# A change to a kernel

A Trainium2 kernel in raw Bass. Each change is traced through the code before it is run; then its result is given, and at the end why.

## The inputs

From the reference program:

~~~python
D_MODEL = 1024
BATCH = 1
SEQ = 256
DEPTH = 2
CHUNK = 64
Q_BLOCK = 128
HEAD_DIM = 64
ROPE_DIM = HEAD_DIM // 4
ROPE_THETA = 500000.0
RMS_EPS = 1e-6
A_HEADS = D_MODEL // (2 * HEAD_DIM)
A_WIDTH = A_HEADS * HEAD_DIM
B_HEADS = D_MODEL // (4 * HEAD_DIM)
B_QK_WIDTH = B_HEADS * 2 * HEAD_DIM
B_VDIM = 2 * HEAD_DIM
B_WIDTH = B_HEADS * B_VDIM
C_WIDTH = D_MODEL // 2
CONV_W = 3
D_HEADS = D_MODEL // (2 * HEAD_DIM)
D_WIDTH = D_HEADS * HEAD_DIM
D_LEFT_CHUNKS = 8
D_BAND = (D_LEFT_CHUNKS + 1) * CHUNK
REL_CLIP = 128
X_HEADS = 4
X_HEAD_DIM = D_MODEL // X_HEADS
N_MEM = 256
D_FF = 2816
N_EVEN = (DEPTH + 1) // 2
N_ODD = DEPTH // 2
EVEN_SIZES = (A_WIDTH, A_WIDTH, A_WIDTH, A_HEADS, B_QK_WIDTH, B_QK_WIDTH, B_WIDTH)
ODD_SIZES = (C_WIDTH, C_WIDTH, C_WIDTH, D_WIDTH, D_WIDTH, D_WIDTH)
EVEN_IN = 3 * A_WIDTH + A_HEADS + 2 * B_QK_WIDTH + B_WIDTH
ODD_IN = 3 * C_WIDTH + 3 * D_WIDTH
EVEN_MIX = A_WIDTH + B_WIDTH
ODD_MIX = C_WIDTH + D_WIDTH
RET_HEADS = 4
def setup_inputs(seed=0):
    out = dict(first_inputs(seed))
    for name, value in second_inputs(seed + 1).items():
        if name != "x":
            out[name + "_2"] = value
    return out
def setup_inputs(seed=0):
    import zlib
    import numpy as np
    out = dict(_drawn_inputs(seed))
    spreads = {}
    factors = {'odd_qk_gains': 8.0,
     'x_qk_gains': 4.244,
     'gla_b_a_2': 17.194,
     'ffn_post_norm_2': 2.785,
     'ffn_pre_norm_2': 3.062,
     'gla_w_a2_2': 2.703,
     'mix_norm_2': 2.764}
    for name, (base, spread) in spreads.items():
        noise = np.random.default_rng([zlib.crc32(name.encode()), seed]).standard_normal(out[name].shape)
        drawn = base * np.exp(spread * noise) if base else spread * noise
        out[name] = jnp.asarray(drawn.astype(out[name].dtype))
    for name, factor in factors.items():
        out[name] = (out[name] * factor).astype(out[name].dtype)
    return out
~~~

## The kernel

This version passes the check below. Parts that the changes do not touch are left out, as marked.

~~~python
from collections import namedtuple
from contextlib import ExitStack
import numpy as np
import concourse.bass as bass
from concourse import mybir
F32 = mybir.dt.float32
F32R = mybir.dt.float32r
I32 = mybir.dt.int32
ALU = mybir.AluOpType
ACT = mybir.ActivationFunctionType
AX = mybir.AxisListType
P = 128
T = 256
D = 1024
KB = D // P
FF = 2816
HB = FF // P
CW = 256
# ... lines 19 to 21 left out
GATE, UP, OTHER = range(3)
RING = 4
BANKS = 4
class Stages:
    pass
# ... lines 27 to 33 stand in the diff
        self.gen = 0
        self.fill = 0
        self.head = 0
        self.rot = 0
        self.att = 0
        self.pv = 0
        self.group = 0
        self.conv = 0
# ... lines 42 to 47 stand in the diff
    at, n = {}, 0
    for name, width in ([(f"ln{l}{j}", 8) for l in range(2) for j in range(5)]
                        + [("pre0", 8), ("pre1", 8), ("mix0", 8), ("mix1", 8), ("post0", 8), ("post1", 8), ("final", 8)]
                        + [("even", 4), ("odd", 2), ("subln", 1), ("x0", 4), ("x1", 4), ("conv", 12),
                           ("ba", 4), ("fb", 1)]):
        at[name] = n
        n += width
    return at, n
def plan_stream(io):
    loads, units, outs, lin = [], [], [], {}
    slot, holder = 0, [None] * RING
    def add(name, chunks, rows, mode, src, need, frees=lambda c: OTHER, width=CW, row0=0):
        nonlocal slot
        u0, o0, halves = len(units), len(outs), width // P
        for c, (w, col) in enumerate(chunks):
            if mode == "T" and slot % 2:
                slot = (slot + 1) % RING
            for k0 in range(row0, rows, 8):
                nk = min(8, rows - k0)
                loads.append((w[k0 * P:(k0 + nk) * P, col:col + width].rearrange("(k p) n -> p k n", p=P), nk, width))
                for half in range(halves):
                    out = o0 + halves * c + half
                    first, last = k0 == row0, k0 + nk == rows
                    if last:
                        outs.append((len(units), frees(c)))
                    i = len(units)
                    units.append(Unit(len(loads) - 1, half, k0, nk, first, last, out, mode, src,
                                      need if src != "hid" else HB * need + k0 + nk, slot, holder[slot],
                                      i + 2 if mode == "T" and half == 0 else i + 1))
                    holder[slot] = units[-1].held
                    slot = (slot + 1) % RING
        lin[name] = Linear(u0, len(units), o0, len(outs))
    def cols(w, c0, n):
        return [(w, c0 + c) for c in range(0, n, CW)]
    gen, fill = 0, 0
# ... lines 83 to 90 left out
    for n in range(2):
# ... lines 92 to 95 left out
        if n == 0:
            w, wo = io["even_w_in"][0], io["even_w_out"][0]
            project(w, ("aq", 0, 512), ("ak", 512, 512), ("av", 1024, 512))
            add("af", [(w, 1536)], KB, "F", "hn", gen, width=P)
            add("memk0", cols(kv, 0, D), KB, "F", "mn", fill)
            project(w, ("bq", 1544, 512), ("bk", 2056, 512), ("bv", 2568, 512))
        else:
            w, wo = io["odd_w_in"][0], io["odd_w_out"][0]
            project(w, ("dq", 1536, 512), ("dk", 2048, 512), ("dv", 2560, 512))
            add("memk1", cols(kv, 0, D), KB, "F", "mn", fill)
# ... lines 106 to 112 stand in the diff
        add(f"xo{n}a", cols(io["x_w_o"][n], 0, D), KB // 2, "F", "mn", fill)
        add(f"xo{n}b", cols(io["x_w_o"][n], 0, D), KB, "F", "mn", fill, row0=KB // 2)
        fill += 1
        ffn(2 * n + 1, fused(io["ffn2_w_in"][n]), io["ffn2_w_out"][n])
    for n in range(2):
# ... lines 118 to 120 left out
        if n == 0:
            w, wo = io["ab_w_in_2"][0], io["ab_w_out_2"][0]
            project(w, *((name, 512 * i, 512) for i, name in enumerate(("rq", "rk", "rv", "rg", "eq", "ek", "ev"))))
        else:
            w, wo = io["gla_w_in_2"][0], io["gla_w_out_2"][0]
# ... lines 126 to 132 stand in the diff
def build(nc, io, out):
    loads, units, outs, lin = plan_stream(io)
    GC, NG = gain_columns()
    freed, count = [], [0, 0, 0]
    for _, kind in outs:
        count[kind] += 1
# ... lines 139 to 145 left out
    with ExitStack() as ctx:
        def sb(name, shape, dt=F32):
            return ctx.enter_context(nc.sbuf_tensor(name, shape, dt))
        def sem(name):
            return ctx.enter_context(nc.semaphore(name))
# ... lines 151 to 160 left out
        t1 = sb("t1", [P, KB, T])
        t2 = sb("t2", [P, KB, T])
        keep = sb("keep", [P, 16, T])
        prob = sb("prob", [P, 3, 2, T])
# ... lines 165 to 176 left out
        work = sb("work", [P, 2 * HB, T])
        ident, ones, ones64, perm_rope, perm_ret = (mats[:, i, :] for i in range(5))
# ... lines 179 to 182 left out
        wide = ctx.enter_context(nc.psum_tensor("wide", [P, 4, 512], F32))
        raw_in = [sem(f"raw_in{i}") for i in range(RING)]
        w_hi_ready, w_lo_ready, unit_done = sem("w_hi_ready"), sem("w_lo_ready"), sem("unit_done")
        gate_evac, out_evac = sem("gate_evac"), sem("out_evac")
        hn_hi_ready, hn_lo_ready = sem("hn_hi_ready"), sem("hn_lo_ready")
        mn_hi_ready, mn_lo_ready = sem("mn_hi_ready"), sem("mn_lo_ready")
        silu_done, hid_mul, hid_hi_ready, hid_lo_ready = sem("silu_done"), sem("hid_mul"), sem("hid_hi_ready"), sem("hid_lo_ready")
        squares_added = sem("squares_added")
        squares, sums_done, std_done, normed = sem("squares"), sem("sums_done"), sem("std_done"), sem("normed")
        const_in, mats_in, mem_in, x_in = sem("const_in"), sem("mats_in"), sem("mem_in"), sem("x_in")
        dve_chain, act_chain, pool_chain = sem("dve_chain"), sem("act_chain"), sem("pool_chain")
        head_sq, head_sums, head_std, head_normed = sem("head_sq"), sem("head_sums"), sem("head_std"), sem("head_normed")
        rot_done, rot_added = sem("rot_done"), sem("rot_added")
        scores, biased, expd, probs, turned, turned_copied = (
            sem("scores"), sem("biased"), sem("expd"), sem("probs"), sem("turned"), sem("turned_copied"))
        attended, att_out = sem("attended"), sem("att_out")
        masks_in, pos_in, lam_in, wa_in, tables_in = (
            sem("masks_in"), sem("pos_in"), sem("lam_in"), sem("wa_in"), sem("tables_in"))
        gate_step = sem("gate_step")
        rope_step = sem("rope_step")
        lam_step = sem("lam_step")
        conv_done = sem("conv_done")
        ret_s, ret_p, ret_o, ret_copied = sem("ret_s"), sem("ret_p"), sem("ret_o"), sem("ret_copied")
# ... lines 206 to 211 stand in the diff
        band_in, band_turned, band_masked = sem("band_in"), sem("band_turned"), sem("band_masked")
        memk_out = work[:, 0:8, :]
        memv = work[:, 8:16, :].rearrange("p b t -> p (b t)").rearrange("p (i n) -> p i n", i=2)
        cat = keep[:, 0:8, :]
        def vals(a, nb):
            return work[:, a:a + nb, :].rearrange("p b t -> p (b t)").rearrange("p (i n) -> p i n", i=2)
# ... lines 218 to 223 left out
        causal, chunked = keep[:, 8:10, :], keep[:, 10:12, :]
        rope_c, rope_s = keep[:, 12:13, :], keep[:, 13:14, :]
        dil_bias = work[:, 4:6, :]
# ... lines 227 to 233 left out
        def half(a, h):
# ... lines 235 to 247 left out
        def order(s):
            c = Counts()
            def span(*names):
                return [i for name in names for i in range(lin[name].u0, lin[name].u1)]
            def project(*names):
                s.project(span(*names))
            def rms(gain=None):
                s.rms(c.norm, gain is not None and wants_column[c.gen - 1])
                c.norm += 1
            def residual(name, scale, gain):
                s.residual(c, name, scale, None if gain is None else GC[gain])
                c.gen += 1
# ... lines 260 to 266 stand in the diff
                c.pv += len(pvs)
                c.group += sum(1 for _, _, out in pvs if out)
            def mean(nb, per, gate, before=()):
                s.mean_norm(c, nb, per, gate, before)
                c.mean += 1
                c.meanb += nb
            def split_cat(a, b):
                s.cat_split(c, range(a, b))
            def rotate(src, perm, cs, sn, between=()):
                s.rotate(c, src, perm, cs, sn, between)
                c.rot += 4
# ... lines 278 to 280 left out
            for n in range(2):
# ... lines 282 to 284 left out
                c.fill += 1
                residual(f"down{2 * n}", 0.5, f"ln{n}1")
                rms("x")
                memk = span(f"memk{n}")
# ... lines 289 to 308 stand in the diff
                c.fill += 1
                residual(f"mixout{n}", 1.0, f"ln{n}2")
                s.cross_keys(c, n)
                rms("x")
                s.cross_attend(c, n, span(f"xq{n}"), span(f"xo{n}a"))
# ... lines 314 to 318 left out
            for n in range(2):
# ... lines 320 to 323 left out
                if n == 0:
                    project("rq", "rk")
                    rotate(work[:, 16:24, :], perm_ret, ret_c, ret_sn, span("rv"))
                    s.retention(span("rg"))
                    mean(4, 1, work[:, 24:28, :], span("eq"))
# ... lines 329 to 335 stand in the diff
                    s.gla_scores(span("gv"))
                    gr = span("gr")
                    s.gla_outputs(gr[0:4])
                    mean(8, 2, work[:, 24:32, :], gr[4:8])
                    split_cat(0, 8)
# ... lines 341 to 352 left out
        def wait_free(eng, o):
            if o >= BANKS:
                kind, n = freed[o - BANKS]
                eng.wait_ge((gate_evac, hid_mul, out_evac)[kind], n)
# ... lines 357 to 363 left out
        def next_of(weave, done, step, steps):
            n = len(weave) * (step + 1) // steps
            return n + 1 if n < len(weave) and units[weave[n]].mode == "T" and units[weave[n]].half else n
# ... lines 367 to 375 left out
        rsum = small[:, 22:28].rearrange("p (s q) -> p s q", s=3)
        rinv = small[:, 28:34].rearrange("p (s q) -> p s q", s=3)
        rinv_lam = small[:, 34:36]
        key_sq, key_sum, key_rstd = work[:, 24:32, :], work[:, 32:36, :], work[:, 36:40, :]
# ... lines 380 to 385 stand in the diff
        block = ctx.enter_context(nc.Block())
        @block.sync
        def _(sp):
            sp.dma_start(gains[:, :], io["gains"]).then_inc(const_in, 16)
            sp.dma_start(x[:, :, :], io["x"].rearrange("(k p) t -> p k t", p=P)).then_inc(x_in, 16)
            for r, (src, nk, width) in enumerate(loads):
                if r == 1:
                    sp.dma_start(mats[:, :, :], io["mats"]).then_inc(mats_in, 16)
                    sp.dma_start(colc[:, :], io["cols"]).then_inc(mats_in, 16)
                if r >= RING:
                    sp.wait_ge(w_lo_ready, last_of_load[r - RING] + 1)
                sp.dma_start(raw[:, r % RING, 0:nk, 0:width], src).then_inc(raw_in[r % RING], 16)
            for k in range(0, KB, 2):
                sp.wait_ge(normed, KB * MEM_NORMS + k + 2)
                sp.dma_start(out.rearrange("(k p) t -> p k t", p=P)[:, k:k + 2, :], t1[:, k:k + 2, :]).then_inc(final_out, 16)
            sp.wait_ge(final_out, 16 * KB // 2)
        @block.tensor
        def _(pe):
            s = Stages()
            state = Progress()
            def unit(i):
# ... lines 407 to 416 left out
                fresh = u.src != "hid" and (i == 0 or units[i - 1][8:10] + (units[i - 1].k0,) != u[8:10] + (u.k0,))
# ... lines 418 to 430 left out
                else:
# ... lines 432 to 434 left out
                    pair, t = u.slot - u.half, u.half
                    pe.wait_ge(w_hi_ready, i - u.half + 2)
                    pe.wait_ge(w_lo_ready, i - u.half + 2)
# ... lines 438 to 443 left out
                        mm = nc.tensor.matmul(bank, al, wh, start=False, stop=j == u.nk - 1)
                mm.then_inc(unit_done, 1)
                if state.sums is not None and u.src == "hn" and i >= BANKS - 1:
# ... lines 447 to 452 stand in the diff
            def sum_squares():
                i, column = state.sums
                state.sums = None
                pe.wait_ge(squares_added, 7 * (i + 1))
                mm = nc.tensor.matmul(wide[:, 0, 0:T], ones, t1[:, 0, :], start=True, stop=True)
# ... lines 458 to 470 left out
            def ffn_up(f, n, c, gain):
                l = lin[f"up{f}"]
                for j, i in enumerate(range(l.u0, l.u1)):
                    unit(i)
                    if n is not None and j == 11:
                        pe.wait_ge(squares_added, 7 * (c.norm + 1))
                        nc.tensor.matmul(wide[:, 1, 0:T], ones, t1[:, 0, :], start=True, stop=True).then_inc(sums_done, 1)
            def head_norm(c, src, nb, per, gain, before, after):
                take(before)
                pe.wait_ge(head_sq, c.head + 1)
# ... lines 481 to 486 left out
            def rotate(c, src, perm, cs, sn, between):
                if c.rot == 0:
                    pe.wait_ge(head_normed, c.head)
                else:
# ... lines 491 to 498 stand in the diff
            def attend(c, items, pvs, scale, between, final):
# ... lines 500 to 515 stand in the diff
                            o = wide[:, i % 2, T * t:T * t + T]
                            for e in range(len(q)):
                                mm = nc.tensor.matmul(o, q[e][:, P * t:P * t + P], k[e],
                                                      start=e == 0, stop=e == len(q) - 1 and gate is None)
                            if gate is not None:
# ... lines 521 to 524 left out
                    if i - 2 in pv_of:
                        n = pv_of[i - 2]
                        pe.wait_ge(probs, c.att + i - 1)
# ... lines 528 to 535 left out
                    if i - 3 in pv_of:
                        n = pv_of[i - 3]
                        pe.wait_ge(turned_copied, c.pv + n + 1)
                        if fresh and group:
                            pe.wait_ge(att_out, group)
                        for v, e, p0 in pvs[n][1]:
                            m = v.shape[2]
                            for kt in range(2):
                                mm = nc.tensor.matmul(wide[p0:p0 + m, 3, T * e:T * e + T], v[:, kt, :], probT[:, n % 2, kt, :],
                                                      start=kt == 0, stop=kt == 1)
# ... lines 546 to 554 stand in the diff
                    for b in range(2):
                        mm = nc.tensor.matmul(wide[:, 2 + b, :], ones, key_sum[:, 2 * b:2 * b + 2, :].rearrange("p b t -> p (b t)"),
                                              start=True, stop=True)
                    mm.then_inc(keys_sums, 1)
                def score(h):
# ... lines 560 to 562 left out
                    if h >= 2:
                        pe.wait_ge(biased, c.att + h - 1)
# ... lines 565 to 572 left out
                    if h >= 2:
                        pe.wait_ge(att_out, c.group + h - 1)
# ... lines 575 to 579 left out
                def turn(h):
                    pe.wait_ge(probs, c.att + h + 1)
# ... lines 582 to 588 left out
                def weigh(h):
                    pe.wait_ge(turned_copied, c.pv + h + 1)
                    pe.wait_ge(query_std, 4 * n + min(h + 2, 4))
                    if h:
                        pe.wait_ge(att_out, c.group + h)
# ... lines 594 to 621 left out
            def band_bias(c):
                pe.wait_ge(band_in, 16 * 9)
                pe.wait_ge(head_std, c.head)
                for h in range(8):
                    if h >= 4:
                        pe.wait_ge(band_masked, h - 3)
                    nc.tensor.matmul(wide[:, h % 4, :], reverse, band(h).rearrange("p q k -> p (q k)"), start=True, stop=True)\
# ... lines 629 to 639 stand in the diff
                            mm = nc.tensor.matmul(wide[:, h % 2, T * kt:T * kt + T], work[:, 20 + h, P * kt:P * kt + P],
                                                  work[:, 16 + h, :], start=True, stop=True)
                        mm.then_inc(ret_s, 1)
                    if h:
# ... lines 644 to 650 left out
                    upto = next_of(between, taken, h, 5)
                    take(between[taken:upto])
                    taken = upto
            def mean_norm(c, nb, per, gate, before):
                for step in range(2):
# ... lines 656 to 661 left out
                    src = cat if step == 0 else t1
# ... lines 663 to 726 left out
        def _(act):
            s = Stages()
            state = Progress()
            def link(ins):
                state.chain += 1
                ins.then_inc(act_chain, 1)
                act.wait_ge(act_chain, state.chain)
            def split_after(i):
                while state.split < len(units) and (units[state.split].free or 0) <= i + 1:
                    n, u = state.split, units[state.split]
                    act.wait_ge(raw_in[u.raw % RING], 16 * (u.raw // RING + 1))
                    if u.free is not None:
                        act.wait_ge(unit_done, u.free)
                    nc.scalar.activation(w_hi[:, u.slot, 0:u.nk, :], raw[:, u.raw % RING, 0:u.nk, P * u.half:P * u.half + P],
                                         ACT.Copy).then_inc(w_hi_ready, 1)
# ... lines 742 to 747 stand in the diff
            def logs():
                nc.scalar.preload_act_table_set("natural_log_exp_and_others")
            def rsqrt(out, mean_scale, sums, between):
                link(nc.scalar.activation(between, sums, ACT.Ln, scale=mean_scale, bias=eps_col))
                return nc.scalar.activation(out, between, ACT.Exp, scale=-0.5)
# ... lines 753 to 758 left out
            def square(k):
                nc.scalar.activation(t1[:, k, :], x[:, k, :], ACT.Square).then_inc(squares, 1)
            def first_fill(gain):
# ... lines 762 to 770 left out
                nc.scalar.activation(rope_s, hidf[:, 0:1, :], ACT.Sin).then_inc(rope_step, 1)
                nc.scalar.activation(hidf[:, 1:2, :], hidf[:, 0:1, :], ACT.Sin, scale=0.5).then_inc(rope_step, 1)
            def rms(i, column):
# ... lines 774 to 777 left out
                rsqrt(rstd[:, 0, :], 1.0 / D, wide[:, 0, 0:T], rstd[:, 1, :]).then_inc(std_done, 1)
# ... lines 779 to 793 left out
            def ffn_up(f, n, c, gain):
# ... lines 795 to 797 left out
                for ch in range(FF // CW):
# ... lines 799 to 807 left out
                    if n is not None and ch == 1:
                        act.wait_ge(mem_in, 16 * (n + 1))
                        for k in range(8):
                            nc.scalar.activation(t1[:, k, :], keep[:, k, :], ACT.Square).then_inc(squares, 1)
                    if n is not None and ch == 3:
                        act.wait_ge(sums_done, c.norm + 1)
                        rsqrt(t2[:, 0, :], 1.0 / D, wide[:, 1, 0:T], t2[:, 1, :]).then_inc(std_done, 1)
                        if c.fill:
                            act.wait_ge(unit_done, last_reader["mn", c.fill - 1] + 1)
                        for k in range(8):
                            act.wait_ge(normed, 8 * n + k + 1)
                            nc.scalar.activation(mn_hi[:, k, :], t1[:, k, :], ACT.Copy).then_inc(mn_hi_ready, 1)
            def cat_split(c, blocks):
                if c.group:
                    act.wait_ge(att_out, c.group)
                act.wait_ge(head_normed, c.head)
                if c.conv:
                    act.wait_ge(conv_done, 4 * c.conv)
                act.wait_ge(unit_done, last_reader["mn", c.fill - 1] + 1)
                for k in blocks:
                    if c.mean:
                        act.wait_ge(mean_normed, c.meanb - len(blocks) + k + 1)
                    cat_split_blocks([k])
            def cat_split_blocks(blocks):
                for k in blocks:
                    nc.scalar.activation(mn_hi[:, k, :], cat[:, k, :], ACT.Copy).then_inc(mn_hi_ready, 1)
            def head_norm(c, src, nb, per, gain, before, after):
                act.wait_ge(out_evac, state.evac)
                act.wait_ge(gate_step, 4)
                if c.group:
                    act.wait_ge(att_out, c.group)
                if c.head:
                    act.wait_ge(head_normed, c.head)
                nc.scalar.activation(t1[:, 0:nb, :], src, ACT.Square).then_inc(head_sq, 1)
                take(before)
                logs()
                act.wait_ge(head_sums, c.head + 1)
                o, i = t2[:, 0:nb, :].rearrange("p (b a) t -> p b (a t)", a=2), wide[:, 0:nb // 2, :]
# ... lines 846 to 855 stand in the diff
                        for qt in range(2):
                            p = prob[:, g % 3, qt, :]
                            e = nc.scalar.activation(p, p, ACT.Exp, bias=nmax[:, g % 3, qt:qt + 1],
                                                     accum_out=rsum[:, g % 3, qt:qt + 1])
                        e.then_inc(expd, 1)
                    if i - 2 in pv_of:
# ... lines 862 to 865 left out
                        nc.scalar.activation(probT[:, n % 2, :, :], wide[:, 2, :].rearrange("p (k q) -> p k q", k=2),
                                             ACT.Copy).then_inc(turned_copied, 1)
                    if final and i - 3 in pv_of and pvs[pv_of[i - 3]][2]:
# ... lines 869 to 877 stand in the diff
                def square_query(h):
                    act.wait_ge(out_evac, freed[units[xq[2 * h + 1]].out][1])
                    nc.scalar.activation(t1[:, 2 * h:2 * h + 2, :], work[:, 16 + 2 * h:18 + 2 * h, :], ACT.Square)\
# ... lines 881 to 889 left out
                def exponent(h):
# ... lines 891 to 896 left out
                    e.then_inc(expd, 1)
                def copy_turned(h):
# ... lines 899 to 901 left out
                    nc.scalar.activation(probT[:, h % 2, :, :], wide[:, 2, :].rearrange("p (k q) -> p k q", k=2),
                                         ACT.Copy).then_inc(turned_copied, 1)
                def high_out(h):
                    act.wait_ge(att_out, c.group + h + 1)
                    cat_split_blocks([2 * h, 2 * h + 1])
                act.wait_ge(unit_done, last_reader["mn", c.fill - 1] + 1)
# ... lines 908 to 960 left out
            def rotate(c, src, perm, cs, sn, between):
                take(between)
            def gla_gates(between):
# ... lines 964 to 976 left out
                nc.scalar.activation(work[:, 0:4, :], work[:, 0:4, :], ACT.Exp, scale=1.0 / 16.0).then_inc(gla_act, 1)
                last = b.rearrange("p h t -> p (h t)").rearrange("p (c j) -> p c j", j=64)[:, :, 63]
                nc.scalar.activation(g_decay, last, ACT.Exp, scale=1.0 / 16.0).then_inc(gla_act, 1)
# ... lines 980 to 994 left out
        def _(dve):
            s = Stages()
            state = Progress()
            def link(ins):
                state.chain += 1
                ins.then_inc(dve_chain, 1)
                dve.wait_ge(dve_chain, state.chain)
            def split_after(i):
                while state.split < len(units) and (units[state.split].free or 0) <= i + 1:
                    n, u = state.split, units[state.split]
                    dve.wait_ge(w_hi_ready, n + 1)
                    if u.free is not None:
                        dve.wait_ge(unit_done, u.free)
                    nc.vector.tensor_tensor(w_lo[:, u.slot, 0:u.nk, :], raw[:, u.raw % RING, 0:u.nk, P * u.half:P * u.half + P],
                                            w_hi[:, u.slot, 0:u.nk, :].bitcast(F32), ALU.subtract).then_inc(w_lo_ready, 1)
# ... lines 1010 to 1015 stand in the diff
                    if name == "af":
# ... lines 1017 to 1023 stand in the diff
                        ins = nc.vector.tensor_copy(dest_ap(i), ps)
                    elif u.mode == "F":
                        ins = nc.vector.tensor_tensor(dest_ap(i), ps, rstd[:, 0, :], ALU.mult)
                    else:
                        ins = nc.vector.tensor_scalar(dest_ap(i), ps, rcol[:, u.half:u.half + 1], None, ALU.mult)
                    ins.then_inc(out_evac, 1)
                    state.evac = freed[u.out][1]
                    split_after(i)
# ... lines 1032 to 1034 left out
                link(nc.vector.tensor_scalar(gain_col("subln"), gain_col("subln"), 1.0 - LAMBDA_INIT, None, ALU.mult))
# ... lines 1036 to 1043 left out
            def first_fill(gain):
# ... lines 1045 to 1052 left out
                nc.vector.tensor_reduce(lam_sum, pr, AX.X, ALU.add).then_inc(lam_step, 1)
# ... lines 1054 to 1079 left out
            def cat_split(c, blocks):
                for k in blocks:
                    dve.wait_ge(mn_hi_ready, 8 * c.fill + k + 1)
                    nc.vector.tensor_tensor(mn_lo[:, k, :], cat[:, k, :], mn_hi[:, k, :].bitcast(F32), ALU.subtract)\
# ... lines 1084 to 1090 stand in the diff
                    if u.last:
                        k = u.out - l.o0
                        dve.wait_ge(unit_done, n + 1)
                        if u.src == "hid":
                            link(nc.vector.scalar_tensor_tensor(hidf[:, k % 2, :], out_ap(u.out), scale, rstd[:, 0, :],
                                                                ALU.mult, ALU.mult))
                            nc.vector.tensor_tensor(x[:, k, :], x[:, k, :], hidf[:, k % 2, :], ALU.add).then_inc(out_evac, 1)
                        else:
                            nc.vector.tensor_tensor(x[:, k, :], x[:, k, :], out_ap(u.out), ALU.add).then_inc(out_evac, 1)
# ... lines 1100 to 1108 left out
            def ffn_up(f, n, c, gain):
                l = lin[f"up{f}"]
                def scaled(h):
# ... lines 1112 to 1127 left out
                for ch in range(FF // CW):
# ... lines 1129 to 1136 left out
                    if n is not None and ch == 3:
                        dve.wait_ge(std_done, c.norm + 1)
                        def mem_low(k):
                            dve.wait_ge(mn_hi_ready, 8 * c.fill + k + 1)
# ... lines 1141 to 1148 left out
            def head_norm(c, src, nb, per, gain, before, after):
                take(before)
                dve.wait_ge(head_std, c.head + 1)
                if not before:
                    dve.wait_ge(head_sq, c.head + 1)
                for b in range(nb):
                    ins = nc.vector.scalar_tensor_tensor(src[:, b, :], src[:, b, :], gain_col(gain[b]), t2[:, b, :],
                                                         ALU.mult, ALU.mult)
                ins.then_inc(head_normed, 1)
                take(after)
            def rotate(c, src, perm, cs, sn, between):
                if c.rot == 0:
                    dve.wait_ge(head_normed, c.head)
# ... lines 1162 to 1184 stand in the diff
                        dve.wait_ge(scores, g + 1)
                        if i - 3 in pv_of:
                            dve.wait_ge(turned, c.pv + pv_of[i - 3] + 1)
                        if i >= 2:
                            dve.wait_ge(probs, g - 1)
                        src = wide[:, i % 2, :].rearrange("p (q k) -> p q k", q=2)
# ... lines 1191 to 1197 stand in the diff
                        link(nc.vector.reciprocal(rinv[:, g % 3, :], rsum[:, g % 3, :]))
                        p = prob[:, g % 3, :, :]
                        if partner is None:
                            nc.vector.tensor_tensor(p, p, rinv[:, g % 3, :].unsqueeze(2).to_broadcast([P, 2, T]), ALU.mult)\
                                .then_inc(probs, 1)
                        else:
                            link(nc.vector.tensor_scalar(rinv_lam, rinv[:, g % 3, :], neg_lam, None, ALU.mult))
                            dve.wait_ge(probs, g)
                            for qt in range(2):
                                ins = nc.vector.scalar_tensor_tensor(p[:, qt, :], p[:, qt, :], rinv_lam[:, qt:qt + 1],
                                                                     prob[:, (g - 1) % 3, qt, :], ALU.mult, ALU.add)
                            ins.then_inc(probs, 1)
                    if i - 3 in pv_of and pvs[pv_of[i - 3]][2]:
                        n = pv_of[i - 3]
                        b = pvs[n][2]
                        dve.wait_ge(attended, c.pv + n + 1)
                        nc.vector.tensor_copy(cat[:, b[0]:b[-1] + 1, :],
# ... lines 1215 to 1223 stand in the diff
                nc.vector.tensor_tensor(key_sum, pairs[:, :, 0, :], pairs[:, :, 1, :], ALU.add).then_inc(keys_added, 1)
                k = memk_out.rearrange("p (h e) t -> p h e t", e=2)
                for e in range(2):
                    ins = nc.vector.tensor_scalar(k[:, :, e, :], k[:, :, e, :], x_gain[:, 2 * n + e:2 * n + e + 1], None, ALU.mult)
                ins.then_inc(keys_scaled, 1)
            def cross_attend(c, n, xq, xo):
                def bias(h):
# ... lines 1231 to 1237 left out
                    if h >= 2:
                        dve.wait_ge(probs, g - 1)
                    for qt in range(2):
                        ins = nc.vector.scalar_tensor_tensor(prob[:, g % 3, qt, :], wide[:, h % 2, T * qt:T * qt + T],
# ... lines 1242 to 1245 left out
                def normalise(h):
                    g = c.att + h
                    dve.wait_ge(expd, g + 1)
                    link(nc.vector.reciprocal(rinv[:, g % 3, :], rsum[:, g % 3, :]))
                    p = prob[:, g % 3, :, :]
                    nc.vector.tensor_tensor(p, p, rinv[:, g % 3, :].unsqueeze(2).to_broadcast([P, 2, T]), ALU.mult)\
                        .then_inc(probs, 1)
# ... lines 1253 to 1290 left out
            def band_bias(c):
                for h in range(8):
                    dve.wait_ge(band_turned, h + 1)
                    for qt in range(2):
                        ins = nc.vector.tensor_tensor(band(h)[:, qt, :], wide[:, h % 4, T * (1 - qt):T * (1 - qt) + T],
                                                      chunked_odd[:, qt, :], ALU.add)
                    ins.then_inc(band_masked, 1)
            def conv(ids):
                cb, cc, ch, y = work[:, 24:28, :], work[:, 28:32, :], work[:, 32:36, :], t1[:, 0:4, :]
# ... lines 1300 to 1310 left out
            def retention(between):
                taken = 0
                for h in range(5):
# ... lines 1314 to 1322 left out
                    upto = next_of(between, taken, h, 5)
                    take(between[taken:upto])
                    taken = upto
# ... lines 1326 to 1343 left out
            def gla_gates(between):
# ... lines 1345 to 1347 left out
                for h in range(4):
                    ins = nc.vector.tensor_scalar(z[:, h, :], wide[:, h, 0:T], gain_col(("ba", h)), None, ALU.add)
# ... lines 1350 to 1363 left out
            def gla_scores(between):
# ... lines 1365 to 1375 left out
                for r in range(2):
                    rows = slice(64 * r, 64 * r + 64)
                    ins = nc.vector.tensor_tensor(g_scores[rows, :, r::2, :].rearrange("p h c q -> p (h c) q"),
# ... lines 1379 to 1382 left out
            def gla_outputs(between):
                for n in range(3):
                    for h in range(4):
                        dve.wait_ge(gla_mm, 4 + 4 * n + h)
                        if n == 0:
                            ins = nc.vector.tensor_copy(g_state[:, 0, h, :], wide[:, h, 0:T])
                        else:
                            dve.wait_ge(gla_dve, 5 + 4 * (n - 1) + h + 1)
                            ins = nc.vector.scalar_tensor_tensor(g_state[:, n, h, :], g_state[:, n - 1, h, :],
# ... lines 1392 to 1408 left out
        def _(pool):
# ... lines 1410 to 1462 left out
def constants():
# ... lines 1464 to 1478 left out
    cols = np.zeros((P, 4), f32)
# ... lines 1480 to 1498 left out
    rot = np.stack([np.cos(ret), np.sin(ret), np.cos(dil), np.sin(dil)], axis=1).astype(f32)
# ... lines 1500 to 1532 left out
def kernel(**inputs):
# ... lines 1534 to 1539 left out
    io = {k[3:]: nc.dram_tensor(k, a.shape, mybir.dt.from_np(a.dtype), kind="ExternalInput").ap() for k, a in arrays.items()}
# ... lines 1541 to 1544 left out
~~~

## The check

Each version is built for the chip and then run in the instruction-level simulator with its race detector on. The run must end, and the outputs must be finite and agree with the reference within bounds. A version can fail by a data race, a semaphore race, a deadlock, NaN or inf, wrong values, a read of memory that it has not written, or a refusal by the build. The simulator fills memory that was never written with NaN and refuses most reads of bytes that still belong to an earlier tile. The race detector takes semaphore waits and drains, with what follows from them, as order. Queue order serves between TensorE's matmuls and transposes, except in the row-tile case below; on another engine it does not order a compute instruction's write after an earlier compute instruction's read, whatever the distance. It also counts as data races, when nothing orders them, two engines on one PSUM bank and 32-partition quadrant, reads included; two matmuls from different row tiles of one tiling mode into one bank and quadrant; and two Pool instructions in which different Q7 cores both read or both write the same 16 partitions, the cores being counted from each operand's start partition. A wait on an engine's compute instruction covers its earlier compute instructions. Most reads of SBUF or PSUM bytes last written under another tensor's name are refused, padding included.

## Change 1, to the kernel above

~~~diff
--- before.py
+++ after.py
@@ -27,7 +27,8 @@
 class Progress:
     def __init__(self):
         self.split = self.evac = self.chain = 0
-        self.sums = None
+        self.sums = self.at = None
+        self.scaled = 0
 class Counts:
     def __init__(self):
         self.norm = 0
@@ -42,6 +43,7 @@
         self.mean = 0
         self.meanb = 0
 Unit = namedtuple("Unit", "raw half k0 nk first last out mode src need slot free held")
+PARTIAL = ("xo0a", "xo1a", "mixout0a", "mixout2a")
 VALUES = ("av", "bv", "dv", "rv", "ev", "gv")
 Linear = namedtuple("Linear", "u0 u1 o0 o1")
 def gain_columns():
@@ -106,7 +108,9 @@
             project(w, ("cb", 0, 512), ("cc", 512, 512), ("ch", 1024, 512))
         add(f"memv{n}", cols(kv, D, D), KB, "T", "mn", fill)
         gen, fill = gen + 1, fill + 1
-        add(f"mixout{n}", cols(wo, 0, D), KB, "F", "mn", fill)
+        if n == 0:
+            add("mixout0a", cols(wo, 0, D), KB // 2, "F", "mn", fill)
+        add(f"mixout{n}", cols(wo, 0, D), KB, "F", "mn", fill, row0=0 if n else KB // 2)
         fill += 1
         project(io["x_w_q"][n], (f"xq{n}", 0, D))
         gen += 1
@@ -126,7 +130,9 @@
             add("ga", [(w, 2960)], KB, "F", "hn", gen, width=P)
             project(w, ("gq", 0, 512), ("gk", 512, 512), ("gv", 1024, 1024), ("gr", 2048, 1024))
         gen += 1
-        add(f"mixout{2 + n}", cols(wo, 0, D), KB, "F", "mn", fill)
+        if n == 0:
+            add("mixout2a", cols(wo, 0, D), KB // 2, "F", "mn", fill)
+        add(f"mixout{2 + n}", cols(wo, 0, D), KB, "F", "mn", fill, row0=0 if n else KB // 2)
         fill += 1
         ffn(5 + 2 * n, paired(io["ffn_post_w_gate_2"][n], io["ffn_post_w_up_2"][n]), io["ffn_post_w_down_2"][n])
     return loads, units, outs, lin
@@ -206,6 +212,7 @@
         gla_mm, gla_dve, gla_act = sem("gla_mm"), sem("gla_dve"), sem("gla_act")
         mean_off, mean_sums, mean_act, mean_normed = sem("mean_off"), sem("mean_sums"), sem("mean_act"), sem("mean_normed")
         final_out = sem("final_out")
+        inverted = sem("inverted")
         keys_sq, keys_added, keys_scaled, keys_sums, keys_std = (
             sem("keys_sq"), sem("keys_added"), sem("keys_scaled"), sem("keys_sums"), sem("keys_std"))
         query_sq, query_sums, query_std = sem("query_sq"), sem("query_sums"), sem("query_std")
@@ -260,7 +267,14 @@
             def head(src, nb, per, gain, before=(), after=()):
                 s.head_norm(c, src, nb, per, gain, before, after)
                 c.head += 1
-            def att(kind, between=(), final=False):
+            def spread(ids, steps=11):
+                lists, taken = [], 0
+                for i in range(steps):
+                    upto = next_of(ids, taken, i, steps)
+                    lists.append(ids[taken:upto])
+                    taken = upto
+                return lists
+            def att(kind, between, final=False):
                 items, pvs, scale = attention(kind)
                 s.attend(c, items, pvs, scale, between, final)
                 c.att += len(items)
@@ -289,20 +303,19 @@
                 if n == 0:
                     project("aq", "ak", "av", "af")
                     s.forget_gates(c)
-                    head(work[:, 16:24, :], 8, 64, ["even"] * 4 + [("even", 1)] * 4, memk[0:4], memk[4:8])
-                    att("A", span("bq", "bk"))
-                    memv = span("memv0")
-                    head(work[:, 24:32, :], 8, 64, [("even", 2)] * 4 + [("even", 3)] * 4, span("bv"), memv[0:4])
-                    rotate(work[:, 24:32, :], perm_rope, rope_c, rope_s, memv[4:8])
-                    split_cat(0, 4)
-                    att("B")
-                    head(cat[:, 4:8, :], 4, 128, ["subln"] * 4)
+                    head(work[:, 16:24, :], 8, 64, ["even"] * 4 + [("even", 1)] * 4, memk[0:2], memk[2:5])
+                    att("A", spread(memk[5:8] + span("bq", "bk")))
+                    bv, memv, half = span("bv"), span("memv0"), span("mixout0a")
+                    head(work[:, 24:32, :], 8, 64, [("even", 2)] * 4 + [("even", 3)] * 4, bv[0:2], bv[2:4] + memv[0:2])
+                    rotate(work[:, 24:32, :], perm_rope, rope_c, rope_s, memv[2:4])
+                    att("B", [memv[4:6], memv[6:8], [(0, 4)], half[0:1], half[1:2], half[2:3], half[3:4], [], [], [], []])
+                    head(cat[:, 4:8, :], 4, 128, ["subln"] * 4, half[4:6], half[6:8])
                     split_cat(4, 8)
                 else:
                     project("dq", "dk", "dv")
                     head(work[:, 16:24, :], 8, 64, ["odd"] * 4 + [("odd", 1)] * 4, memk[0:4], memk[4:8])
                     s.band_bias(c)
-                    att("D", span("cb", "cc", "ch"))
+                    att("D", spread(span("cb", "cc", "ch")))
                     s.conv(span("memv1"))
                     c.conv += 1
                     split_cat(0, 8)
@@ -329,7 +342,7 @@
                     split_cat(0, 4)
                     project("ek")
                     rotate(work[:, 28:36, :], perm_rope, dil_c, dil_sn, span("ev"))
-                    att("E", final=True)
+                    att("E", spread(span("mixout2a")), final=True)
                 else:
                     project("ga", "gq")
                     s.gla_gates(span("gk"))
@@ -380,6 +393,8 @@
         query_rstd = small[:, 50:58].rearrange("p (h q) -> p h q", h=4)
         x_gain = small[:, 58:62]
         lam_sum, lam_exp, neg_lam = small[:, 40:42], small[:, 42:44], small[:, 44:45]
+        def scale_by_act(items):
+            return items[0][2] is chunked or items[0][2] is dil_bias
         fills = {"hn": (hn_hi, hn_lo, hn_hi_ready, hn_lo_ready), "mn": (mn_hi, mn_lo, mn_hi_ready, mn_lo_ready)}
         def forget_z(i):
             return t2[0:8, 2 + i, :]
@@ -447,6 +462,8 @@
                     sum_squares()
             def take(ids):
                 for i in ids:
+                    if isinstance(i, tuple):
+                        continue
                     unit(i)
                     if units[i].last:
                         state.evac = freed[units[i].out][1]
@@ -491,8 +508,8 @@
                     pe.wait_ge(out_evac, state.evac)
                 if c.mean:
                     pe.wait_ge(mean_act, 6 * c.mean)
-                for b in range(4):
-                    pe_rot = nc.tensor.matmul(wide[:, b, :], perm, src[:, 2 * b:2 * b + 2, :].rearrange("p b t -> p (b t)"),
+                for n, b in enumerate((0, 2, 1, 3)):
+                    pe_rot = nc.tensor.matmul(wide[:, n, :], perm, src[:, 2 * b:2 * b + 2, :].rearrange("p b t -> p (b t)"),
                                               start=True, stop=True)
                     pe_rot.then_inc(rot_done, 1)
                 take(between)
@@ -500,16 +517,17 @@
                 pv_of = {it: n for n, (it, _, _) in enumerate(pvs)}
                 pe.wait_ge(head_std, c.head)
                 pe.wait_ge(head_normed, c.head)
-                if c.rot:
-                    pe.wait_ge(rot_added, c.rot)
+                rotated = scale_by_act(items)
                 if c.mean:
                     pe.wait_ge(mean_act, 6 * c.mean)
                 if items[0][3] is not None:
                     pe.wait_ge(gate_step, 4)
-                group, fresh, taken = c.group, True, 0
+                group, fresh = c.group, True
                 for i in range(len(items) + 3):
                     if i < len(items):
                         q, k, bias, gate, _ = items[i]
+                        if rotated and i in (0, 2):
+                            pe.wait_ge(rot_added, c.rot - 2 + i)
                         if i >= 2:
                             pe.wait_ge(biased, c.att + i - 1)
                         for t in range(2):
@@ -546,9 +564,7 @@
                         mm.then_inc(attended, 1)
                         fresh = bool(pvs[n][2])
                         group += fresh
-                    upto = next_of(between, taken, i, len(items) + 3)
-                    take(between[taken:upto])
-                    taken = upto
+                    take(between[i])
             def cross_attend(c, n, xq, xo):
                 def key_sums():
                     pe.wait_ge(keys_added, n + 1)
@@ -629,11 +645,12 @@
                         .then_inc(band_turned, 1)
                 pe.wait_ge(band_masked, 8)
             def retention(between):
-                pe.wait_ge(rot_added, 8)
                 pe.wait_ge(out_evac, state.evac)
                 v, taken = vals(36, 4), 0
                 for h in range(5):
                     if h < 4:
+                        if h < 2:
+                            pe.wait_ge(rot_added, 6 + 2 * h)
                         if h >= 2:
                             pe.wait_ge(ret_p, h - 1)
                         for kt in range(2):
@@ -742,6 +759,9 @@
                     state.split = n + 1
             def take(ids):
                 for i in ids:
+                    if isinstance(i, tuple):
+                        cat_split(state.at, range(*i))
+                        continue
                     if units[i].last:
                         state.evac = freed[units[i].out][1]
                     split_after(i)
@@ -846,10 +866,20 @@
                 rsqrt(o, 1.0 / per, i, o).then_inc(head_std, 1)
                 take(after)
             def attend(c, items, pvs, scale, between, final):
-                pv_of, taken, group = {it: n for n, (it, _, _) in enumerate(pvs)}, 0, c.group
+                pv_of, group = {it: n for n, (it, _, _) in enumerate(pvs)}, c.group
+                by_act = scale_by_act(items)
+                state.at = c
                 if final:
                     act.wait_ge(unit_done, last_reader["mn", c.fill - 1] + 1)
                 for i in range(len(items) + 3):
+                    if by_act and 1 <= i <= len(items) and items[i - 1][4] is None:
+                        g = c.att + i - 1
+                        state.scaled += 1
+                        act.wait_ge(inverted, state.scaled)
+                        for qt in range(2):
+                            p = prob[:, g % 3, qt, :]
+                            e = nc.scalar.activation(p, p, ACT.Copy, scale=rinv[:, g % 3, qt:qt + 1])
+                        e.then_inc(probs, 1)
                     if i < len(items):
                         g = c.att + i
                         act.wait_ge(biased, g + 1)
@@ -869,9 +899,7 @@
                         group += 1
                         act.wait_ge(att_out, group)
                         cat_split_blocks(pvs[pv_of[i - 3]][2])
-                    upto = next_of(between, taken, i, len(items) + 3)
-                    take(between[taken:upto])
-                    taken = upto
+                    take(between[i])
             def cross_keys(c, n):
                 nc.scalar.activation(key_sq, memk_out, ACT.Square).then_inc(keys_sq, 1)
             def cross_attend(c, n, xq, xo):
@@ -1010,6 +1038,9 @@
                     state.split = n + 1
             def take(ids):
                 for i in ids:
+                    if isinstance(i, tuple):
+                        cat_split(state.at, range(*i))
+                        continue
                     u, name = units[i], name_of[i]
                     dve.wait_ge(unit_done, i + 1)
                     ps = out_ap(u.out)
@@ -1017,7 +1048,7 @@
                         ins = nc.vector.tensor_tensor(forget_z(0), ps[0:8], rstd[0:8, 0, :], ALU.mult)
                     elif name == "ga":
                         ins = nc.vector.tensor_tensor(t2[96:128, 6, :], ps[96:128], rstd[96:128, 0, :], ALU.mult)
-                    elif name in ("xo0a", "xo1a"):
+                    elif name in PARTIAL:
                         k = u.out - lin[name].o0
                         ins = nc.vector.tensor_tensor(x[:, k, :], x[:, k, :], ps, ALU.add)
                     elif u.src == "mn":
@@ -1084,7 +1115,7 @@
                         .then_inc(mn_lo_ready, 1)
             def residual(c, name, scale, gain):
                 l, later = lin[name], []
-                if name in ("xo0b", "xo1b"):
+                if name in ("xo0b", "xo1b", "mixout0", "mixout2"):
                     dve.wait_ge(out_evac, freed[l.o0 - 1][1])
                 for n in range(l.u0, l.u1):
                     u = units[n]
@@ -1162,23 +1193,26 @@
                 else:
                     dve.wait_ge(tables_in, 16 * 3)
                     dve.wait_ge(out_evac, state.evac)
-                for b in range(4):
-                    pair = src[:, 2 * b:2 * b + 2, :]
-                    dve.wait_ge(rot_done, c.rot + b + 1)
-                    nc.vector.tensor_tensor(t1[:, 2 * b:2 * b + 2, :], wide[:, b, :].rearrange("p (a t) -> p a t", a=2),
+                for n, b in enumerate((0, 2, 1, 3)):
+                    pair, turned_pair = src[:, 2 * b:2 * b + 2, :], t1[:, 2 * b:2 * b + 2, :]
+                    dve.wait_ge(rot_done, c.rot + n + 1)
+                    nc.vector.tensor_tensor(turned_pair, wide[:, n, :].rearrange("p (a t) -> p a t", a=2),
                                             sn.to_broadcast([P, 2, T]), ALU.mult)
-                    ins = nc.vector.tensor_tensor(pair, pair, cs.to_broadcast([P, 2, T]), ALU.mult)
-                link(ins)
-                for b in range(4):
-                    pair = src[:, 2 * b:2 * b + 2, :]
-                    nc.vector.tensor_tensor(pair, pair, t1[:, 2 * b:2 * b + 2, :], ALU.add).then_inc(rot_added, 1)
+                    link(nc.vector.tensor_tensor(pair, pair, cs.to_broadcast([P, 2, T]), ALU.mult))
+                    nc.vector.tensor_tensor(pair, pair, turned_pair, ALU.add).then_inc(rot_added, 1)
                 take(between)
             def attend(c, items, pvs, scale, between, final):
-                pv_of, taken = {it: n for n, (it, _, _) in enumerate(pvs)}, 0
+                pv_of = {it: n for n, (it, _, _) in enumerate(pvs)}
+                by_act = scale_by_act(items)
+                state.at = c
                 dve.wait_ge(masks_in, 32)
                 if c.head == 4:
                     dve.wait_ge(band_masked, 8)
                 for i in range(len(items) + 3):
+                    if by_act and 1 <= i <= len(items) and items[i - 1][4] is None:
+                        g = c.att + i - 1
+                        dve.wait_ge(expd, g + 1)
+                        nc.vector.reciprocal(rinv[:, g % 3, :], rsum[:, g % 3, :]).then_inc(inverted, 1)
                     if i < len(items):
                         g = c.att + i
                         bias = items[i][2]
@@ -1191,7 +1225,7 @@
                         link(nc.vector.scalar_tensor_tensor(prob[:, g % 3, :, :], src, scale, bias, ALU.mult, ALU.add))
                         nc.vector.tensor_reduce(nmax[:, g % 3, :], prob[:, g % 3, :, :], AX.X, ALU.max, negate=True)\
                             .then_inc(biased, 1)
-                    if 1 <= i <= len(items):
+                    if 1 <= i <= len(items) and not (by_act and items[i - 1][4] is None):
                         g = c.att + i - 1
                         partner = items[i - 1][4]
                         dve.wait_ge(expd, g + 1)
@@ -1215,9 +1249,7 @@
                                               wide[:, 3, 0:T * len(b)].rearrange("p (b t) -> p b t", t=T)).then_inc(att_out, 1)
                         if final:
                             cat_split(c, b)
-                    upto = next_of(between, taken, i, len(items) + 3)
-                    take(between[taken:upto])
-                    taken = upto
+                    take(between[i])
             def cross_keys(c, n):
                 dve.wait_ge(keys_sq, n + 1)
                 pairs = key_sq.rearrange("p (h e) t -> p h e t", e=2)
~~~

### Trace

1. Hunks in order.
- `Progress` gains `at`, `scaled`; `PARTIAL` is new.
- `plan_stream` cuts mixout0 and mixout2 into rows 0-3 (`mixout0a`, `mixout2a`) and rows 4-7.
- Semaphore `inverted` is new.
- `spread` builds 11 lists, and `att` takes lists.
- The n == 0 order moves memk, memv, the cat split (0,4) and the first half of mixout0. E carries `mixout2a`.
- `scale_by_act` is new. `take` skips tuples on PE and runs `cat_split` for them on ACT and DVE.
- `rotate` uses pair order 0,2,1,3 over wide banks 0..3, and DVE finishes each pair.
- PE `attend` and `retention` wait on `rot_added` in two steps.
- ACT multiplies prob by rinv for partnerless B and E items, and DVE only inverts.
- `take` and `residual` on DVE know the halves.

2. Stream order. The plan gives af, memk0 (8 units), bq 4, bk 4, bv 4, memv0 8, mixout0a 8, mixout0 8. The new order takes memk 0:2, 2:5, then 5:8+bq+bk (11 units over 11 steps), bv 0:2, bv 2:4 + memv 0:2, memv 2:4, 4:6, 6:8, half 0..3 singly, 4:6, 6:8, then the residual. Nothing is skipped or doubled. Mode T pairs stay together in every list. For E, `8*(i+1)//11` gives 0,1,2,2,3,4,5,5,6,7,8, so all eight are taken if the loop has 11 trips. A, B and D have 8 items by their head counts. E's item list is left out.

3. Shapes. `mixout0a`: `range(0, 4, 8)` gives k0=0, nk=4. `mixout0`: `range(4, 8, 8)` gives k0=4, nk=4. This is the form that `xo{n}a` and `xo{n}b` use. `fresh` compares k0, so the second half waits anew. The wait lines inside `unit` are left out.

4. Can mixout0a read mn too early, or overwrite memv's operand? The tuple sits in list 2; memv ends in list 1. ACT `cat_split` waits `unit_done` for `last_reader["mn", c.fill - 1] + 1`, the last memv unit. `c` is the live Counts, not yet advanced, so c.group names A's outputs, blocks 0-3. B's `att_out` copies write blocks 4-7. DVE writes mn_lo after `mn_hi_ready`, so it inherits the wait. PE takes half[0] at i=3, after both engines' step 2. Could step 2 form a cycle? ACT needs memv done (PE step 1), and PE's step 2 does not need the split. It runs through.

5. x updated during attention. `x[:, k, :] += ps` comes from `PARTIAL`. x's readers fed hn, whose fills PE waited for before units that DVE evacuated, or the squares, which precede the `std_done` that DVE waits for in `rms`, so reads precede. The second add in `residual` follows `wait_ge(out_evac, freed[l.o0 - 1][1])`, now including mixout0 and mixout2, which is the same-engine read-after-write wait the Trainium skill's VectorE page calls for. `src` is mn, so no rstd is owed.

6. Rotation. PE's n-th matmul goes to bank n with pair b in 0,2,1,3; DVE reads bank n after `c.rot + n + 1`, the same order. The in-place multiply follows the matmul that read the pair. `link` covers the turned_pair and pair writes before the add. B: c.rot=4, so i=0 waits 2: blocks 24,25,28,29, enough for items 0..3, and banks 0,1 are drained. i=2 waits 4 before scores, before the turn into bank 2 and before anything in bank 3. E: 10 and 12. Retention: 6 at h=0 (blocks 16,17,20,21), 8 at h=1, before h=2. These hold.

7. Does dropping the full wait leave values unevacuated? bv is evacuated before rotate on DVE. ev is evacuated in rotate's `take(between)`, after the adds, but PE's first weighing at i=3 waits through probs or `turned_copied`, which descend from `biased`, issued by DVE after that take. Covered.

8. The split softmax. Step i: DVE top waits expd for item i-1, inverts, increments `inverted`; ACT top waits it, copies with scale, increments `probs`; then DVE waits scores and gives biased i, and ACT does exp i. Step 1: expd 1, inverted 1, probs item 0. Tail step i=8 still handles item 7. No engine waits on a later step of another. exp to Copy on ACT is ordered through expd and inverted. rsum is rewritten by exp g+3 only after a later DVE `biased`. rinv slot g%3 is rewritten after a later expd, which covers ACT's read.

9. `probs` now has two incrementers: does that make a semaphore race? In B: item 0 ACT; item 1 DVE after `wait_ge(probs, g)`; item 2 ACT after `inverted`, issued by DVE behind item 1's increment, and a wait on an engine's compute instruction covers its earlier compute instructions; item 3 DVE waits again. The last B item is DVE, so cross and D continue in order. E is all ACT, starting behind an `inverted`. Serialised.

10. prob slots in B at i=3: item 3 takes item 0's slot, which DVE read in item 1's partner step. `if i >= 2: wait_ge(probs, g - 1)` demands items 0 and 1, so that read is complete. At i=4, item 1's slot is guarded by `turned`. In E every item should have a turned wait. rinv_lam is rewritten two steps on, after probs of the earlier item.

11. Subln head. ACT waits `out_evac` to half[3], evacuated by DVE at step 6, then att_out, squares, and takes half 4:6; PE takes the same before head_sq. No cycle. DVE now skips the head_sq wait, but head_std comes later on ACT and covers the Square's read of cat.

12. Legality and names. ACT.Copy with a [P,1] scale, SBUF to SBUF fp32: the Trainium skill's ScalarE page allows a per-partition scale pointer. `half` becomes local to `order`; no printed line of it calls the function. `next_of` exists when `order` runs. `scale_by_act` relies on the left-out `attention` handing over the `chunked` and `dil_bias` objects themselves; this is unseen.

13. Weighing. No printed line leaves a hazard. The riskiest access is B's write of item 3's bias into item 0's slot beside two engines' `probs` increments, closed by `dve.wait_ge(probs, g - 1)` and the chain through `inverted`. What remains lies in left-out lines: `unit`'s mn wait, E's item count and the identity test. The forecast is a pass.

Verdict before the run: it passes the check (chance of passing: 80 in 100).

### Result

The version passed the check. It also gave the right result on a Trainium2 chip.

## Why change 1 passed

A near version failed with a data race:

~~~text
PsumBankConflict: PSUM bank conflict (core 0): PE WRITE(wide) and the earlier DVE READ(wide) both use PSUM bank 5, partitions 0-31, and nothing orders them: the earlier instruction is DVE instruction #345 and engine PE is only synchronized with DVE instructions through #344.
Prior Instruction I-27058 : DVE TensorTensor wait:S[rot_done]>=3 out=[dt.float32@t1_set+512:[[2048, 128], [1, 512]]] in=[dt.float32@wide_set+512:[[2048, 128], [1, 512]], dt.float32@keep_set+3328:[[4096, 128], [0, 2], [1, 256]]] op=AluOpType.mult 
[cut]
~~~

From that version to this one:

~~~diff
--- before.py
+++ after.py
@@ -509,6 +509,6 @@
                 if c.mean:
                     pe.wait_ge(mean_act, 6 * c.mean)
-                for b in (0, 2, 1, 3):
-                    pe_rot = nc.tensor.matmul(wide[:, b, :], perm, src[:, 2 * b:2 * b + 2, :].rearrange("p b t -> p (b t)"),
+                for n, b in enumerate((0, 2, 1, 3)):
+                    pe_rot = nc.tensor.matmul(wide[:, n, :], perm, src[:, 2 * b:2 * b + 2, :].rearrange("p b t -> p (b t)"),
                                               start=True, stop=True)
                     pe_rot.then_inc(rot_done, 1)
@@ -527,6 +527,6 @@
                     if i < len(items):
                         q, k, bias, gate, _ = items[i]
-                        if rotated and i % 4 == 0:
-                            pe.wait_ge(rot_added, c.rot - 2 + i // 2)
+                        if rotated and i in (0, 2):
+                            pe.wait_ge(rot_added, c.rot - 2 + i)
                         if i >= 2:
                             pe.wait_ge(biased, c.att + i - 1)
@@ -650,6 +650,6 @@
                 for h in range(5):
                     if h < 4:
-                        if h % 2 == 0:
-                            pe.wait_ge(rot_added, 6 + h)
+                        if h < 2:
+                            pe.wait_ge(rot_added, 6 + 2 * h)
                         if h >= 2:
                             pe.wait_ge(ret_p, h - 1)
@@ -1197,5 +1197,5 @@
                     pair, turned_pair = src[:, 2 * b:2 * b + 2, :], t1[:, 2 * b:2 * b + 2, :]
                     dve.wait_ge(rot_done, c.rot + n + 1)
-                    nc.vector.tensor_tensor(turned_pair, wide[:, b, :].rearrange("p (a t) -> p a t", a=2),
+                    nc.vector.tensor_tensor(turned_pair, wide[:, n, :].rearrange("p (a t) -> p a t", a=2),
                                             sn.to_broadcast([P, 2, T]), ALU.mult)
                     link(nc.vector.tensor_tensor(pair, pair, cs.to_broadcast([P, 2, T]), ALU.mult))
~~~

The likeliest break was the early release of PE after only half of a rotation. In B's attention `c.rot` is 4, so `pe.wait_ge(rot_added, c.rot - 2 + i)` lets score items 0 and 1 start at `rot_added` 2. They write `wide[:, i % 2, ...]`, banks 0 and 1 of `wide`. Because the rotation matmul writes `wide[:, n, :]` and DVE reads the same `n`, the two finished pairs (b = 0 and 2) sat in exactly those banks. From i = 2, PE also waits `biased`, which DVE issues after all four adds.

The near version indexed `wide` by `b`. Its two finished pairs had drained banks 0 and 2, while bank 1 held b = 1, third in order. The message's DVE read is that one: `rot_done`>=3, input `wide_set+512`, output `t1_set+512`; `keep_set+3328` is 13*256, `rope_s`, so this is B's rotation. PE was synchronised only through #344. The message does not print the PE instruction; likely it is item 1's score matmul. Its wait at i = 0 had the same value, 2, so the bank index is what cured this pair.

The deciding rule, in the message and on the Trainium skill's PSUM page, is that two engines' accesses to one bank and quadrant must be ordered.

The trace in hindsight. Step 6 decided it: "the n-th matmul goes to bank n", and at i=0 "banks 0,1 are drained". That is the fact the near version lacked. Recounted: `c.rot` 4 gives waits 2 and 4, and E's 12 gives 10 and 12. Step 13 ranked the prob slot as riskiest, though the near run broke at the bank that step 6 had closed. Steps 2, 6, 10 and 12 leaned on the left-out `attention` for E's item count, the blocks each item uses, E's turned waits and the bias objects; step 3 leaned on unprinted waits in `unit`. The result settles these for the version as run, on the simulator and on the chip.

To carry over. When a full wait after a reordered PSUM producer is split so that a consumer starts early, check which banks the finished part has drained, as well as which operands are ready, against the banks the consumer writes first.
